# A change to a kernel

A Trainium2 kernel in raw Bass for eight cores. Each change is traced through the code before it is run; then its result is given, and at the end why.

## The reference

~~~python
import math
import jax, jax.numpy as jnp
from jax import lax
import numpy as np
D_MODEL = 2048
BATCH = 4
SEQ = 2048
DEPTH = 1
DA_HEADS = 8
DA_HEAD_DIM = 64
D_ATTN = DA_HEADS * 2 * DA_HEAD_DIM
ROPE_THETA = 500000.0
ROT_DIM = DA_HEAD_DIM // 4
Q_BLOCK = 128
D_CONV = 1024
CONV_WIDTH = 31
NORM_EPS = 1e-6
SUBLN_EPS = 1e-5
LN_EPS = 1e-5
SPLITS = (D_ATTN, D_ATTN, D_ATTN, D_ATTN, 2 * D_CONV, D_CONV, D_MODEL, D_MODEL)
D_IN = D_ATTN * 4 + 2 * D_CONV + D_CONV + 2 * D_MODEL
kernel_name = 'hybrid_diffattn_conformer_gated_merge'
def lambda_init_fn(layer):
    return 0.8 - 0.6 * math.exp(-0.3 * layer)
def rms_norm(x, w, eps):
    xf = x.astype(jnp.float32)
    y = xf * lax.rsqrt(jnp.mean(xf * xf, axis=-1, keepdims=True) + eps)
    return (y * w.astype(jnp.float32)).astype(x.dtype)
def layer_norm(x, g, b, eps):
    xf = x.astype(jnp.float32)
    mu = jnp.mean(xf, axis=-1, keepdims=True)
    xc = xf - mu
    var = jnp.mean(xc * xc, axis=-1, keepdims=True)
    y = xc * lax.rsqrt(var + eps) * g.astype(jnp.float32) + b.astype(jnp.float32)
    return y.astype(x.dtype)
def partial_rotary(x, positions):
    half = ROT_DIM // 2
    inv_freq = ROPE_THETA ** (-jnp.arange(0, ROT_DIM, 2, dtype=jnp.float32) / ROT_DIM)
    ang = positions.astype(jnp.float32)[:, None] * inv_freq[None, :]
    cos = jnp.cos(ang)[None, :, None, None, :]
    sin = jnp.sin(ang)[None, :, None, None, :]
    xf = x.astype(jnp.float32)
    x1 = xf[..., :half]
    x2 = xf[..., half:ROT_DIM]
    r1 = (x1 * cos - x2 * sin).astype(x.dtype)
    r2 = (x2 * cos + x1 * sin).astype(x.dtype)
    return jnp.concatenate([r1, r2, x[..., ROT_DIM:]], axis=-1)
def diff_attention(q, k, v, lam):
    B, S, H, _, d = q.shape
    nb = S // Q_BLOCK
    scale = d ** -0.5
    qb = q.reshape(B, nb, Q_BLOCK, H, 2, d).transpose(1, 0, 2, 3, 4, 5)
    kpos = jnp.arange(S)
    neg = jnp.finfo(jnp.float32).min
    def block(args):
        qblk, i = args
        s = jnp.einsum('bqhcd,bkhcd->bhcqk', qblk, k,
                       preferred_element_type=jnp.float32) * scale
        qpos = i * Q_BLOCK + jnp.arange(Q_BLOCK)
        mask = qpos[:, None] >= kpos[None, :]
        s = jnp.where(mask, s, neg)
        p = jax.nn.softmax(s, axis=-1)
        a = p[:, :, 0] - lam * p[:, :, 1]
        return jnp.einsum('bhqk,bkhe->bqhe', a.astype(v.dtype), v)
    o = lax.map(block, (qb, jnp.arange(nb)))
    return o.transpose(1, 0, 2, 3, 4).reshape(B, S, H, 2 * d)
def causal_depthwise_conv(u, w, b):
    c = u.shape[-1]
    y = lax.conv_general_dilated(
        u, w[:, None, :].astype(u.dtype), window_strides=(1,),
        padding=[(CONV_WIDTH - 1, 0)], dimension_numbers=('NWC', 'WIO', 'NWC'),
        feature_group_count=c)
    return y + b.astype(u.dtype)
def setup_inputs(seed: int = 0) -> dict:
    key = jax.random.key(seed)
    ks = jax.random.split(key, 20)
    f32 = jnp.float32
    L = DEPTH
    def nrm(k, shape, scale):
        return jax.random.normal(k, shape, f32) * scale
    return {
        'x': jax.random.normal(ks[0], (BATCH, SEQ, D_MODEL), f32),
        'norm_pre_w': 1.0 + nrm(ks[1], (L, D_MODEL), 0.01),
        'w_in': nrm(ks[2], (L, D_MODEL, D_IN), D_MODEL ** -0.5),
        'lambda_q1': nrm(ks[3], (L, DA_HEAD_DIM), 0.1),
        'lambda_k1': nrm(ks[4], (L, DA_HEAD_DIM), 0.1),
        'lambda_q2': nrm(ks[5], (L, DA_HEAD_DIM), 0.1),
        'lambda_k2': nrm(ks[6], (L, DA_HEAD_DIM), 0.1),
        'subln_w': 1.0 + nrm(ks[7], (L, 2 * DA_HEAD_DIM), 0.01),
        'w_o_attn': nrm(ks[8], (L, D_ATTN, D_MODEL), D_ATTN ** -0.5),
        'b_glu': nrm(ks[9], (L, 2 * D_CONV), 0.01),
        'w_dw': nrm(ks[10], (L, CONV_WIDTH, D_CONV), CONV_WIDTH ** -0.5),
        'b_dw': nrm(ks[11], (L, D_CONV), 0.01),
        'ln_g': 1.0 + nrm(ks[12], (L, D_CONV), 0.01),
        'ln_b': nrm(ks[13], (L, D_CONV), 0.01),
        'w_pw2': nrm(ks[14], (L, D_CONV, D_MODEL), D_CONV ** -0.5),
        'b_pw2': nrm(ks[15], (L, D_MODEL), 0.01),
        'w_out': nrm(ks[16], (L, D_MODEL, D_MODEL), D_MODEL ** -0.5),
        'norm_post_w': 1.0 + nrm(ks[17], (L, D_MODEL), 0.01),
    }
def reference(x, norm_pre_w, w_in, lambda_q1, lambda_k1, lambda_q2, lambda_k2, subln_w,
              w_o_attn, b_glu, w_dw, b_dw, ln_g, ln_b, w_pw2, b_pw2, w_out, norm_post_w):
    B, S, _ = x.shape
    positions = jnp.arange(S)
    split_points = [int(p) for p in np.cumsum(SPLITS)[:-1]]
    for l in range(DEPTH):
        h = rms_norm(x, norm_pre_w[l], NORM_EPS)
        proj = h @ w_in[l]
        q, k, v, z_a, u_glu, z_c, ga, gc = jnp.split(proj, split_points, axis=-1)
        q = partial_rotary(q.reshape(B, S, DA_HEADS, 2, DA_HEAD_DIM), positions)
        k = partial_rotary(k.reshape(B, S, DA_HEADS, 2, DA_HEAD_DIM), positions)
        v = v.reshape(B, S, DA_HEADS, 2 * DA_HEAD_DIM)
        lam_init = lambda_init_fn(l)
        lam = (jnp.exp(jnp.sum(lambda_q1[l].astype(jnp.float32) * lambda_k1[l].astype(jnp.float32)))
               - jnp.exp(jnp.sum(lambda_q2[l].astype(jnp.float32) * lambda_k2[l].astype(jnp.float32)))
               + lam_init)
        o = diff_attention(q, k, v, lam)
        o = rms_norm(o, subln_w[l], SUBLN_EPS) * (1.0 - lam_init)
        o = o.reshape(B, S, D_ATTN) * jax.nn.silu(z_a)
        y_attn = o @ w_o_attn[l]
        u = u_glu + b_glu[l]
        u = u[..., :D_CONV] * jax.nn.sigmoid(u[..., D_CONV:])
        u = causal_depthwise_conv(u, w_dw[l], b_dw[l])
        u = layer_norm(u, ln_g[l], ln_b[l], LN_EPS)
        u = jax.nn.silu(u) * jax.nn.silu(z_c)
        y_conv = u @ w_pw2[l] + b_pw2[l]
        m = jax.nn.sigmoid(ga) * y_attn + jax.nn.sigmoid(gc) * y_conv
        out = m @ w_out[l]
        x = x + rms_norm(out, norm_post_w[l], NORM_EPS)
    return x
~~~

## The kernel

This version passes the check below. Parts that the changes do not touch are left out, as marked.

~~~python
import math
from contextlib import ExitStack
import numpy as np
import ml_dtypes
import concourse.bass as bass
import concourse.mybir as mybir
from concourse.bass_utils import run_bass_kernel_spmd
F32 = mybir.dt.float32
BF16 = mybir.dt.bfloat16
I32 = mybir.dt.int32
AF = mybir.ActivationFunctionType
ALU = mybir.AluOpType
# ... lines 13 to 17 left out
C_Q, C_K, C_V, C_ZA, C_GLU, C_ZC, C_GA, C_GC = 0, 1024, 2048, 3072, 4096, 6144, 7168, 9216
# ... lines 19 to 23 left out
class Trk:
# ... lines 25 to 37 left out
    def _wait(self, e, key, val):
# ... lines 39 to 43 left out
        self.prog[e].append(('wait', key, val))
# ... lines 45 to 70 left out
    def op(self, e, fn, reads=(), writes=(), sig=True):
        self._deps(e, reads, writes)
        if sig:
            self.cnt[e] += 1
            tok = (e, self.cnt[e])
            if e == 'pe':
                self.pe_dirty = False
        else:
            tok = (e, self.cnt[e] + 1)
            if e == 'pe':
                self.pe_dirty = True
        self.prog[e].append(('op', fn, sig))
        self._record(tok, reads, writes)
        return tok
    def dma(self, e, out, in_, reads=(), writes=(), key=None):
        assert key is not None
# ... lines 87 to 89 left out
        self.dcnt[key] = self.dcnt.get(key, 0) + 16
        self.prog[e].append(('dma', (out, in_), key))
# ... lines 92 to 94 left out
    def handover(self, olds, news):
        best = {}
        for o in olds:
            tk = self.lastw.get(o)
            toks = list(self.readers.get(o, ()))
            if tk is not None:
                toks.append(tk)
            for k, v in toks:
                best[k] = max(best.get(k, 0), v)
        for n in news:
            merged = dict(best)
            for k, v in self.readers.get(n, ()):
                merged[k] = max(merged.get(k, 0), v)
            self.readers[n] = list(merged.items())
# ... lines 109 to 111 left out
    def check(self):
# ... lines 113 to 115 left out
        while progress:
            progress = False
            for e in self.ENG:
                p = self.prog[e]
                while ptr[e] < len(p):
                    it = p[ptr[e]]
                    if it[0] == 'wait':
                        if val.get(it[1], 0) < it[2]:
                            break
                    elif it[0] == 'op':
                        if it[2]:
                            val[e] = val.get(e, 0) + 1
                    else:
                        val[it[2]] = val.get(it[2], 0) + 16
# ... lines 130 to 147 left out
def emit(nc, half_d, progs):
    for t in progs:
        t.check()
    def run(e, eng):
        half = eng.value_load(half_d[0:1, 0:1])
        with eng.If(half < 1):
# ... lines 154 to 156 left out
    with nc.Block() as block:
        @block.tensor
        def _(eng):
            run('pe', eng)
        @block.scalar
        def _(eng):
            run('act', eng)
        @block.vector
        def _(eng):
            run('dve', eng)
        @block.gpsimd
        def _(eng):
            run('pool', eng)
        @block.sync
        def _(eng):
            run('sp', eng)
def panel_cols():
    def rng(c, n=256):
        return list(range(c, c + n))
    def dims(c, j):
        return [c + 64 * hc + 8 * jj + d for jj in (2 * j, 2 * j + 1) for hc in range(16) for d in range(8)]
# ... lines 178 to 191 stand in the diff
        self.half = half
        if half == 0:
            self.first, self.no, self.halo, self.nx = 0, 1152, 0, 0
            self.xg = ((0, 384), (384, 384), (768, 384))
            self.xtg = ()
            self.fg = ((0, 384), (384, 384), (768, 384))
            self.slots = ((0, 2), (2, 2), (4, 2), (6, 2), (8, 1))
            self.rate = 6
        else:
            self.first, self.no, self.halo, self.nx = 1152, 896, 32, 1152
# ... lines 202 to 213 left out
    def steps(self):
        out = []
        for si, (q0, nq) in enumerate(self.slots):
            t0 = self.first // 128 + q0
            lst = []
            if nq == 2:
                lst.append([(t0, 0, 256, 0, True), (t0 + 1, 128, 128, 256, True)])
                lst += [[(k, 0, 256, 0, False), (k + 1, 0, 256, 256, False)] for k in range(0, t0, 2)]
            else:
                r = t0 % 4
                ent = [(t0 - r + i, 0, 128, 128 * i, False) for i in range(r)] + [(t0, 0, 128, 128 * r, True)]
                lst.append(ent)
                lst += [[(k + i, 0, 128, 128 * i, False) for i in range(4)] for k in range(0, t0 - r, 4)]
            for n, ent in enumerate(lst):
                out.append((si, q0, nq, ent, n == 0, n == len(lst) - 1))
        return out
def build():
# ... lines 231 to 233 left out
    half_d = dram("half", [1, 1], I32)
# ... lines 235 to 249 left out
    with es:
        ps = es.enter_context(nc.psum_tensor("ps", [128, 4096], F32))[:, :]
# ... lines 252 to 254 left out
        for half in range(2):
            with ExitStack() as mem:
                t = Trk(nc, es, sem, dsem)
                program(nc, t, Half(half), io, ps, mem)
                progs.append(t)
        emit(nc, half_d, progs)
    return nc
class Bump:
    def __init__(self, base, at=0):
        self.base, self.at = base, at
    def bf(self, n):
        v = self.base[:, self.at // 2:self.at // 2 + n]
        self.at += 2 * n
        return v
# ... lines 269 to 275 left out
def program(nc, t, H, io, ps, mem):
    NO, NH, NU, NX, HALO, NT, NK = H.no, H.nh, H.nu, H.nx, H.halo, H.nt, H.nk
    XM, FM = max(n for _, n in H.xg), max(n for _, n in H.fg)
    NG = len(H.fg)
    KG = H.kg
    half = H.half
    def sb(name, cols, dt):
        return mem.enter_context(nc.sbuf_tensor("%s%d" % (name, half), [128, cols], dt))[:, :]
    hTo_a = sb("hTo", 16 * NH, BF16)
    hTx_a = sb("hTx", 16 * NX, BF16) if NX else None
    wring = sb("wring", 16384, BF16)
    zoz_a = sb("zoz", NT * 1024, BF16)
# ... lines 288 to 292 left out
    r1 = sb("r1", 48640 if half == 0 else 38336, BF16)
    hTo = hTo_a.rearrange("p (a n) -> p a n", a=16)
    hTx = hTx_a.rearrange("p (a n) -> p a n", a=16) if NX else None
    uT = uT_a.rearrange("p (c n) -> p c n", c=8)
    zoz = zoz_a.rearrange("p (i n) -> p i n", i=NT)
# ... lines 298 to 306 left out
    sublnw = cfs[:, CF_SUBLN:CF_SUBLN + 128]
# ... lines 308 to 312 left out
    rcol = small[:, 16:32]
# ... lines 314 to 322 left out
    def bank(b, n=512, off=0):
        return ps[:, 512 * b + off:512 * b + off + n]
# ... lines 325 to 328 left out
    Sx = m.f32(NX) if NX else None
    u4 = m.bf(4 * NU).rearrange("p (j n) -> p j n", j=4)
    xq_at = m.at
    wdg = [m.bf(1024).rearrange("p (k n) -> p k n", k=32) for k in range(2)]
# ... lines 333 to 336 left out
    m.at = max(m.at, mq.at)
# ... lines 338 to 341 left out
    zat = [mz.f32(512) for k in range(2)]
    assert mz.at <= m.at
    dg = [m.f32(128) for k in range(3)]
    Rx = m.f32(NX) if NX else None
# ... lines 346 to 351 left out
    assert mx.at <= m.at
    cw = m.f32(CW_N)
    w4v = cw[:, 0:256].rearrange("p (c k) -> p c k", c=8)
    lamv = cw[:, 256:512]
    m = Bump(r1)
    csb = m.f32(2 * FM)
    crs = m.f32(2 * FM)
    rp = [m.f32(2 * FM) for k in range(2)]
    kst = [m.bf(FM) for k in range(4)]
# ... lines 361 to 367 stand in the diff
    t0s = [m.f32(128) for k in range(2)]
    zt = [m.f32(FM) for k in range(2)]
    zs = m.f32(FM)
    m = Bump(r1)
    mT = m.bf(16 * NO).rearrange("p (a n) -> p a n", a=16)
    woutA = m.bf(16384).rearrange("p (a n) -> p a n", a=16)
    mo = Bump(zoz_a)
    sga, sgc, f1, f2 = (mo.f32(FM) for k in range(4))
    if NX:
        m2 = Bump(hTx_a)
        ozT = m2.bf(8 * NO).rearrange("p (h n) -> p h n", h=8)
        wopb = [m2.bf(4096).rearrange("p (w a n) -> p w a n", w=2, a=8) for k in range(2)]
    else:
        ozT = m.bf(8 * NO).rearrange("p (h n) -> p h n", h=8)
        wopb = [b.bf(4096).rearrange("p (w a n) -> p w a n", w=2, a=8) for b in (m, mo)]
    mi = Bump(zoz_a)
    xs.append(mi.f32(4 * XM))
# ... lines 385 to 387 left out
    xso = [mi.f32(4 * 280).rearrange("p (a n) -> p a n", a=4) for k in range(3)] if NX else []
    me = Bump(hTo_a)
    xr = [me.f32(D) for k in range(2)]
    ost = [me.f32(D), me.f32(D) if half == 0 else m.f32(D)]
    mu = Bump(uT_a)
    junkG = mu.bf(D)
    wvs = mu.f32(D)
    def load_panel(k, slot):
        dst = wring[:, 4096 * slot:4096 * (slot + 1)]
        for c in range(4):
            t.dma('pool', dst[:, 1024 * c:1024 * (c + 1)], io["wp"][k, :, 1024 * c:1024 * (c + 1)],
                  writes=[('W', slot, c)], key=('Wk', slot, c))
    loaded = set()
    def load_upto(k):
        for n in range(k + 1):
            if n < P_F and n not in loaded:
                loaded.add(n)
                load_panel(n, n % 4)
    def panel(k):
        load_upto(LAST.get(k, k + 3))
        slot = k % 4
        return (wring[:, 4096 * slot:4096 * (slot + 1)].rearrange("p (a n) -> p a n", a=16),
                [('W', slot, c) for c in range(4)])
# ... lines 411 to 416 left out
    def lam_setup():
        for k in range(2):
            lv = lamv[:, 128 * k:128 * k + 64]
            t.op('dve', lambda e, k=k, lv=lv: e.tensor_tensor(out=lv, in0=lv, in1=lamv[:, 128 * k + 64:128 * k + 128], op=ALU.mult),
# ... lines 421 to 426 left out
    def rsqrt_ops(out, src, n, scale, eps, rd, wr):
        v, ti, a, b = nt_v[:, 0:n], nt_i[:, 0:n], nt_a[:, 0:n], nt_b[:, 0:n]
        f = [lambda: t.op('dve', lambda e: e.tensor_scalar(out=v, in0=src, scalar1=scale, scalar2=eps, op0=ALU.mult, op1=ALU.add),
                          reads=rd + ['small'], writes=['nt_v']),
             lambda: t.op('dve', lambda e: e.tensor_scalar(out=ti.bitcast(I32), in0=v.bitcast(I32), scalar1=1, scalar2=None,
                                                           op0=ALU.logical_shift_right), reads=['nt_v', 'small'], writes=['nt_i']),
             lambda: t.op('dve', lambda e: e.tensor_scalar(out=b, in0=v, scalar1=-0.5, scalar2=None, op0=ALU.mult),
                          reads=['nt_v', 'small'], writes=['nt_b']),
             lambda: t.op('dve', lambda e: e.tensor_scalar(out=out.bitcast(I32), in0=ti.bitcast(I32), scalar1=-1.0, scalar2=float(0x5f3759df),
                                                           op0=ALU.mult, op1=ALU.add), reads=['nt_i', 'small'], writes=wr)]
        step = [lambda: t.op('dve', lambda e: e.tensor_tensor(out=a, in0=out, in1=out, op=ALU.mult), reads=wr + ['small'], writes=['nt_a']),
                lambda: t.op('dve', lambda e: e.tensor_tensor(out=a, in0=a, in1=b, op=ALU.mult), reads=['nt_a', 'nt_b'], writes=['nt_a']),
                lambda: t.op('dve', lambda e: e.scalar_tensor_tensor(out=out, in0=a, scalar=1.5, in1=out, op0=ALU.add, op1=ALU.mult),
# ... lines 440 to 445 left out
        at = (base + c) * D + 512 * n * q
# ... lines 447 to 455 left out
    def x_half(xv, nm, q, n, dst, hn):
        if q % 2 == 0:
            t.op('dve', lambda e: e.tensor_tensor(out=dst, in0=xv, in1=wpre[:, 4 * q:4 * q + 4].unsqueeze(2).to_broadcast([128, 4, n]), op=ALU.mult),
                 reads=[nm, 'cf'], writes=[hn])
        else:
            for a in range(4):
                t.op('act', lambda e, a=a: e.activation(out=dst[:, a, :], in_=xv[:, a, :], func=AF.Copy, scale=wpre[:, 4 * q + a:4 * q + a + 1]),
                     reads=[nm, 'cf'], writes=[hn])
    def x_sum(xv, nm, q, sv, sn):
# ... lines 465 to 500 left out
        for i, sv in enumerate(srcs):
# ... lines 502 to 537 left out
    def glu_mm(cc, g):
        w, rw = panel(P_GLU + cc)
# ... lines 540 to 542 left out
        for x in (1, 0):
            for dc in range(16):
                t.op('pe', lambda e, dc=dc, x=x: e.matmul(
                    bank(2 * par + x, n), lhsT=w[:, dc, 128 * x:128 * x + 128], rhs=hTo[:, dc, c:c + n],
                    start=(dc == 0), stop=(dc == 15)), reads=[rw[dc // 4], ('hTo', g, dc // 4)], writes=[('ps', 2 * par + x)], sig=(dc == 15))
    def glu_ev(cc, g):
# ... lines 549 to 553 left out
        t.op('dve', lambda e: e.tensor_tensor(out=tgv, in0=bank(2 * par + 1, n), in1=Rg, op=ALU.mult),
# ... lines 555 to 557 left out
        t.op('dve', lambda e: e.tensor_tensor(out=tav, in0=bank(2 * par, n), in1=Rg, op=ALU.mult),
             reads=[('ps', 2 * par), ('R1', g)], writes=[('ta', par)])
        t.op('dve', lambda e: e.scalar_tensor_tensor(out=uT[:, cc, u0:u0 + n], in0=tav, scalar=bglu[:, cc:cc + 1],
                                                     in1=tgv, op0=ALU.add, op1=ALU.mult),
# ... lines 562 to 570 left out
    def wd_build(cc):
        t.op('dve', lambda e: e.tensor_tensor(
            out=wdg[cc % 2], in0=p32.unsqueeze(1).to_broadcast([128, 32, 32]),
            in1=w4v[:, cc, :].unsqueeze(2).to_broadcast([128, 32, 32]), op=ALU.mult),
            reads=['cb', 'cw'], writes=[('wdg', cc % 2)])
    ccnt = [0]
    def conv(cc):
        rd = [('wdg', cc % 2)] + [('u4', i) for i in range(4)]
        for th, (c, n) in enumerate(H.fg):
            b = 4 + ccnt[0] % 2
            ccnt[0] += 1
            for q in range(8):
                for j in range(4):
                    t.op('pe', lambda e, q=q, j=j, c=c, n=n, b=b: e.matmul(
                        ps[32 * j:32 * j + 32, 512 * b:512 * b + n], lhsT=wdg[cc % 2][:, j * 8 + q, :],
                        rhs=u4[:, j, c + 1 + 4 * q:c + 1 + 4 * q + n], start=(q == 0), stop=(q == 7)),
                        reads=rd, writes=[('ps', b)], sig=(q == 7 and j == 3))
            hc = slice(c, c + n)
            yv = ysq[:, 0:n]
            t.op('act', lambda e, b=b, hc=hc, n=n: e.activation(out=yT[:, cc, hc], in_=bank(b, n), func=AF.Identity, bias=bdw[:, cc:cc + 1]),
# ... lines 591 to 602 left out
    all_s1 = [('s1', g) for g in range(NG)]
    all_s2 = [('s2', g) for g in range(NG)]
    def stats():
        for k, sv, nm in ((0, s1, 's1'), (1, s2, 's2')):
            for th, (c, n) in enumerate(H.fg):
                b = 2 + NG * k + th
                t.op('pe', lambda e, b=b, sv=sv, c=c, n=n: e.matmul(bank(b, n), lhsT=onesf, rhs=sv[:, c:c + n], start=True, stop=True),
                     reads=['onesf', (nm, th)], writes=[('ps', b)])
        def banks(b):
            return ps[:, 512 * b:512 * (b + NG)].rearrange("p (g n) -> p g n", g=NG)[:, :, 0:FM]
        def grp(v):
            return v.rearrange("p (g n) -> p g n", g=NG)
        t.op('act', lambda e: e.activation(out=grp(s1), in_=banks(2), func=AF.Copy), reads=[('ps', 2 + k) for k in range(NG)], writes=all_s1)
        t.op('dve', lambda e: e.tensor_tensor(out=s2, in0=s1, in1=s1, op=ALU.mult), reads=all_s1, writes=all_s2)
        t.op('dve', lambda e: e.tensor_tensor(out=grp(s2), in0=banks(2 + NG), in1=grp(s2), op=ALU.subtract),
             reads=[('ps', 2 + NG + k) for k in range(NG)] + all_s2, writes=all_s2)
# ... lines 619 to 621 left out
    def ln_epi(cc):
        yn = [('yT', cc, g) for g in range(NG)]
        t.op('dve', lambda e: e.tensor_tensor(out=yT[:, cc, :], in0=yT[:, cc, :], in1=s1, op=ALU.subtract), reads=yn + all_s1, writes=yn)
        t.op('dve', lambda e: e.tensor_tensor(out=yT[:, cc, :], in0=yT[:, cc, :], in1=s2, op=ALU.mult), reads=yn + all_s2, writes=yn)
        t.op('act', lambda e: e.activation(out=uT[:, cc, 32:NU], in_=yT[:, cc, :], func=AF.Silu, scale=lng[:, cc:cc + 1], bias=lnb[:, cc:cc + 1]),
             reads=yn + ['cf'], writes=[('uT', cc, g) for g in range(3)] + [('u2T', cc, g) for g in range(NG)])
    class Banks:
        def __init__(self, ids):
            self.ids, self.n = ids, 0
        def take(self):
            self.n += 1
            return self.ids[(self.n - 1) % len(self.ids)]
    def tok_tile(kt):
        if kt < NX // 128:
# ... lines 636 to 674 stand in the diff
    kcnt = [0]
    def moving(g):
        c, n, t0, own = KG[g]
        if own:
            return (lambda dc: hTo[:, dc, c:c + n]), own_res, R1[:, c:c + n], own_r
        return (lambda dc: hTx[:, dc, c:c + n]), oth_res, Rx[:, c:c + n], [('Rx', c // 384)]
    def chunk_mm(pk, ci, g, b):
        w, rw = panel(pk)
        get, rd, _, _ = moving(g)
        n = KG[g][1]
        for dc in range(16):
            t.op('pe', lambda e, dc=dc: e.matmul(bank(b, n), lhsT=w[:, dc, 128 * ci:128 * ci + 128], rhs=get(dc), start=(dc == 0), stop=(dc == 15)),
                 reads=[rw[dc // 4]] + rd, writes=[('ps', b)], sig=(dc == 15))
    def chunk_out(isq, j, g, fill):
# ... lines 689 to 691 left out
        at = t0 - H.first if isq else t0
        fill(kst[k][:, 0:n], ('kst', k))
        t.dma('sp', (qsw if isq else ksw)[j][:, :, at:at + n], kst[k][:, 0:n], reads=[('kst', k)],
              writes=[('qs' if isq else 'ks', j, g)], key=('kst', k))
    def kq_plain(pk, isq, jp, ci, g, banks):
        b = banks.take()
        chunk_mm(pk, ci, g, b)
        _, _, rv, rn = moving(g)
        n = KG[g][1]
        chunk_out(isq, 2 * jp + ci, g, lambda o, nm: t.op(
            'dve', lambda e: e.tensor_tensor(out=o, in0=bank(b, n), in1=rv, op=ALU.mult), reads=[('ps', b)] + rn, writes=[nm]))
# ... lines 703 to 707 left out
    def cs_scale(g):
        n = KG[g][1]
        _, _, rv, rn = moving(g)
        t.op('dve', lambda e: e.tensor_tensor(out=pair2(crs, n), in0=pair2(csb, n), in1=rv.unsqueeze(1).to_broadcast([128, 2, n]), op=ALU.mult),
             reads=['csb'] + rn, writes=['crs'])
    def kq_rope(pk, isq, g, banks):
        n = KG[g][1]
        bs = [banks.take(), banks.take()]
        for ci in range(2):
            chunk_mm(pk, ci, g, bs[ci])
        r = [pair2(rp[ci], n) for ci in range(2)]
        for ci in range(2):
            t.op('dve', lambda e, ci=ci: e.tensor_tensor(out=r[ci], in0=bank(bs[ci], n).unsqueeze(1).to_broadcast([128, 2, n]), in1=pair2(crs, n), op=ALU.mult),
                 reads=[('ps', bs[ci]), 'crs'], writes=[('rp', ci)])
        rd = [('rp', 0), ('rp', 1)]
        chunk_out(isq, 0, g, lambda o, nm: t.op('dve', lambda e: e.tensor_tensor(out=o, in0=r[0][:, 0, :], in1=r[1][:, 1, :], op=ALU.subtract),
                                                reads=rd, writes=[nm]))
        chunk_out(isq, 1, g, lambda o, nm: t.op('dve', lambda e: e.tensor_tensor(out=o, in0=r[1][:, 0, :], in1=r[0][:, 1, :], op=ALU.add),
                                                reads=rd, writes=[nm]))
    def load_head(h):
# ... lines 728 to 748 stand in the diff
        h, si, q0, nq, ent, first, last = pairs[n]
        hp = h % 2
        pb = 2 * (n % 2)
        et = ET[n % 3]
        rd = [('KT', hp), ('QT', hp)]
        for k, (kt, qo, qn, o, masked) in enumerate(ent):
            for c in range(2):
                t.op('pe', lambda e, kt=kt, qo=qo, qn=qn, o=o, c=c: e.matmul(
                    bank(pb + c, qn, o), lhsT=KT[hp][64 * c:64 * c + 64, 128 * kt:128 * kt + 128],
                    rhs=QT[hp][64 * c:64 * c + 64, 128 * q0 + qo:128 * q0 + qo + qn], start=True, stop=True),
                    reads=rd, writes=[('ps', pb + c)], sig=(k == len(ent) - 1 and c == 1))
        w = sum(x[2] for x in ent)
        src = ps[:, 512 * pb:512 * pb + 1024].rearrange("p (c n) -> p c n", c=2)[:, :, 0:w]
        t.op('act', lambda e: e.activation(out=et[:, :, 0:w], in_=src, func=AF.Exp, scale=0.125),
             reads=[('ps', pb), ('ps', pb + 1)], writes=[('ET', n % 3)])
        for kt, qo, qn, o, masked in ent:
            if masked:
                v = et[:, :, o:o + 128]
                t.op('dve', lambda e, v=v: e.tensor_tensor(out=v, in0=v, in1=tri.unsqueeze(1).to_broadcast([128, 2, 128]), op=ALU.mult),
# ... lines 768 to 774 stand in the diff
            begin = first and sub not in [y[1] for y in todo[:i]]
            final = last and sub not in [y[1] for y in todo[i + 1:]]
            for c in range(2):
                t.op('pe', lambda e, kt=kt, sub=sub, o=o, c=c, begin=begin, final=final: e.matmul(
                    bank(4 + sub, 129, 256 * c), lhsT=et[:, c, o:o + 128], rhs=VA[slot][:, kt, hl, 0:129],
                    start=(begin and c == 0), stop=(final and c == 1)),
                    reads=[('ET', n % 3), ('VA', slot, kt), ('Vone', slot)], writes=[('ps', 4 + sub)],
                    sig=c == 1 and (i == len(todo) - 1 or final))
        if last:
# ... lines 784 to 786 left out
    def run_late(n):
        for _ in range(min(n, len(late))):
            late.pop(0)[1]()
    def finalize(h, si, q0, nq):
# ... lines 791 to 798 left out
        f = [lambda: t.op('dve', lambda e: e.reciprocal(out=rs, in_=ac[:, :, :, 128]), reads=[an, 'small'], writes=[('rs', fk)]),
             lambda: t.op('dve', lambda e: e.tensor_scalar(out=rs[:, :, 1], in0=rs[:, :, 1], scalar1=neglam, scalar2=None, op0=ALU.mult),
                          reads=[('rs', fk), 'neglam'], writes=[('rs', fk)])]
        for sub in range(nq):
# ... lines 803 to 805 left out
            f += [lambda sub=sub: t.op('dve', lambda e: e.tensor_scalar(out=t0s[sub], in0=ac[:, sub, 0, 0:128], scalar1=rs[:, sub, 0:1],
                                                                        scalar2=None, op0=ALU.mult),
                                       reads=[an, ('rs', fk)], writes=[('t0s', sub)]),
                  lambda sub=sub, oi=oi, on=on: t.op('dve', lambda e: e.scalar_tensor_tensor(
                      out=oi, in0=ac[:, sub, 1, 0:128], scalar=rs[:, sub, 1:2], in1=t0s[sub], op0=ALU.mult, op1=ALU.add),
                      reads=[an, ('rs', fk), ('t0s', sub)], writes=[on]),
                  lambda sub=sub, oi=oi, on=on, i=i: t.op('dve', lambda e: e.scalar_tensor_tensor(
                      out=t0s[sub], in0=oi, scalar=1.0, in1=oi, op0=ALU.mult, op1=ALU.mult, accum_out=ssqh[:, h, i:i + 1]),
                      reads=[on, 'small'], writes=[('t0s', sub), ('ssqh', h, i)])]
        late.extend((fk, x) for x in f)
        if si == NS - 1:
            f = rsqrt_ops(rstdh[:, h, 0:NT], ssqh[:, h, 0:NT], NT, 1.0 / 128, 1e-5, [('ssqh', h, i) for i in range(NT)], [('rstdh', h)])
            def scaled(i):
                v = zoz[:, i, 128 * h:128 * h + 128]
                t.op('dve', lambda e: e.scalar_tensor_tensor(out=v, in0=ob[:, i, :], scalar=rstdh[:, h, i:i + 1], in1=v,
                                                             op0=ALU.mult, op1=ALU.mult),
                     reads=[('osb', h % 2, i), ('rstdh', h), ('oz', i, h)], writes=[('oz', i, h)])
# ... lines 823 to 839 left out
    def oz_turns(h, banks):
        def turn(i0, i1):
            assert h in oz_done
            b = banks.take()
            n = 128 * (i1 - i0)
            for i in range(i0, i1):
                t.op('pe', lambda e, i=i: e.transpose(out=bank_bf(b)[:, 128 * (i - i0):128 * (i - i0) + 128], in_=zoz[:, i, 128 * h:128 * h + 128],
                                                      identity=ident),
                     reads=[('oz', i, h), 'cb'], writes=[('ps', b)], sig=(i == i1 - 1))
            o = ozT[:, h, 128 * i0:128 * i1]
            if h % 2:
                t.op('act', lambda e: e.activation(out=o, in_=bank_bf(b)[:, 0:n], func=AF.Copy), reads=[('ps', b)], writes=[('ozT', h, i0)])
            else:
                t.op('dve', lambda e: e.tensor_copy(out=o, in_=bank_bf(b)[:, 0:n]), reads=[('ps', b)], writes=[('ozT', h, i0)])
        return [lambda i0=i0: turn(i0, min(i0 + 5, NT)) for i0 in range(0, NT, 5)]
    ozT_all = [('ozT', h, i0) for h in range(8) for i0 in range(0, NT, 5)]
    def zc_pieces(cc, g, banks):
        box = {}
        c0, n = H.fg[g]
        def pc(c):
            if c == 0:
                box['b'] = banks.take()
                box['w'], box['rw'] = panel(P_ZC[cc // 2])
            b, w = box['b'], box['w']
            get, rd, rv, rn = moving(g)
            for dc in range(4 * c, 4 * c + 4):
                t.op('pe', lambda e, dc=dc: e.matmul(bank(b, n), lhsT=w[:, dc, 128 * (cc % 2):128 * (cc % 2) + 128], rhs=get(dc),
                                                     start=(dc == 0), stop=(dc == 15)),
                     reads=[box['rw'][dc // 4]] + rd, writes=[('ps', b)], sig=(dc == 15))
            if c == 3:
                p = g % 2
                uv = uT[:, cc, 32 + c0:32 + c0 + n]
                zv, sv = zt[p][:, 0:n], zs[:, 0:n]
                t.op('dve', lambda e: e.tensor_tensor(out=zv, in0=bank(b, n), in1=rv, op=ALU.mult), reads=[('ps', b)] + rn, writes=[('zt', p)])
                t.op('act', lambda e: e.activation(out=sv, in_=zv, func=AF.Tanh, scale=0.5), reads=[('zt', p)], writes=['zs'])
                t.op('dve', lambda e: e.scalar_tensor_tensor(out=zv, in0=sv, scalar=1.0, in1=zv, op0=ALU.add, op1=ALU.mult),
                     reads=[('zt', p), 'zs'], writes=[('zt', p)])
                t.op('dve', lambda e: e.tensor_tensor(out=uv, in0=uv, in1=zv, op=ALU.mult),
                     reads=[('zt', p), ('u2T', cc, g)], writes=[('u2T', cc, g)])
        return [lambda c=c: pc(c) for c in range(4)]
# ... lines 880 to 891 left out
    load_upto(0)
    wait_for('sp', [('W', 0, 1)])
# ... lines 894 to 896 left out
    load_upto(2)
    for i in range(4):
        own_run(i)
    wait_for('sp', [('W', 2, 1)])
# ... lines 901 to 913 left out
    if NX:
# ... lines 915 to 934 left out
    t.handover([('xs', k) for k in range(7)], all_s1 + all_s2 + [('yT', cc, g) for cc in range(8) for g in range(NG)])
# ... lines 936 to 946 left out
    if NX:
# ... lines 948 to 967 left out
    for n, (cc, g) in enumerate((cc, g) for cc in range(3, 8) for g in range(3)):
# ... lines 969 to 972 left out
        for _ in range(2 if n in (2, 5, 8) else 1):
            if NX and nx[0] <= NP:
                oth_run()
    assert nx[0] == (17 if NX else 0)
    t.op('dve', lambda e: e.tensor_scalar(out=sublnw, in0=sublnw, scalar1=1.0 - LAM_INIT, scalar2=None, op0=ALU.mult),
         reads=['cf'], writes=['sublnw'])
    t.op('dve', lambda e: e.tensor_scalar(out=bpw2x, in0=bpw2, scalar1=2.0, scalar2=None, op0=ALU.mult),
         reads=['cf'], writes=['bpw2x'])
    if NX:
        oth_sums()
# ... lines 983 to 996 stand in the diff
        + [('dgx', k) for k in range(9)] + ['ysq', ('ta', 0), ('ta', 1), ('tg', 0), ('tg', 1), ('zat', 0), ('zat', 1), ('dg', 0), ('dg', 1), ('dg', 2)]
    lnbuf = all_s1 + all_s2 + [('yT', cc, g) for cc in range(8) for g in range(NG)]
    kqbuf = ['csb', 'crs', ('rp', 0), ('rp', 1)] + [('kst', k) for k in range(4)]
    t.handover(phase1, kqbuf)
    cs_load(0)
    stats()
    kb = Banks(list(range(8)))
    for g in range(len(KG)):
        cs_scale(g)
        if g + 1 < len(KG):
            cs_load(g + 1)
        kq_rope(P_K0, False, g, kb)
        if g == 0:
            stats_end()
        if g < NG:
            kq_rope(P_Q0, True, g, kb)
    plain = [(False, jp, ci, g) for jp in range(1, 4) for ci in range(2) for g in range(len(KG))] \
        + [(True, jp, ci, g) for jp in range(1, 4) for ci in range(2) for g in range(NG)]
    for n, (isq, jp, ci, g) in enumerate(plain):
        kq_plain((P_Q if isq else P_K) + jp - 1, isq, jp, ci, g, kb)
        if n % 4 == 1 and n // 4 < 8:
            ln_epi(n // 4)
    attbuf = [('KT', 0), ('KT', 1), ('QT', 0), ('QT', 1), ('Vone', 0), ('Vone', 1)] + [('VA', k, u) for k in range(2) for u in range(NK)] \
        + [('ET', k) for k in range(3)] + [('osb', p, i) for p in range(2) for i in range(NT)] + [('accs', 0), ('accs', 1)] \
        + [('t0s', 0), ('t0s', 1), ('zt', 0), ('zt', 1), 'zs']
    t.handover(phase1 + lnbuf + kqbuf + [('Rx', k) for k in range(3)], attbuf)
    load_head(0)
    load_head(1)
# ... lines 1025 to 1056 stand in the diff
        for w in weights:
            assert next(att) == w
            got += w
            upto = min(len(fill), int(round(len(fill) * got / total)))
            while done < upto:
                fill[done]()
                done += 1
        assert done == len(fill)
    for _ in att:
        raise AssertionError
# ... lines 1067 to 1073 left out
    def woutB_load(q4):
        t.dma('pool', wring[:, 4096 * q4:4096 * (q4 + 1)], io["wout"][4 + q4],
              writes=[('W', q4, c) for c in range(4)], key=('woutB', q4))
# ... lines 1077 to 1081 left out
    t.handover(attbuf, [('mT', n, g) for n in range(16) for g in range(NG)] + [('woutA', q) for q in range(4)] + [('ost', 1, 0), ('ost', 1, 1)])
    def f_begin():
        tb = Banks([6, 7, 4, 5])
        for h in (6, 7):
            for f in oz_turns(h, tb):
                f()
        t.handover([('oz', i, h) for i in range(NT) for h in range(8)], ['sga', 'sgc', 'f1', 'f2'] + ([] if NX else [('wop', 1)]))
        wop_load(1)
    it = 0
    for pi in range(8):
        sa, sc = (2 * pi) % 4, (2 * pi + 1) % 4
        wga = wring[:, 4096 * sa:4096 * (sa + 1)].rearrange("p (a n) -> p a n", a=16)
        wgc = wring[:, 4096 * sc:4096 * (sc + 1)].rearrange("p (a n) -> p a n", a=16)
        wsl = wopb[pi % 2]
        for ci in range(2):
            nch = pi * 2 + ci
            cs = slice(128 * ci, 128 * ci + 128)
            for tg, (c0, n) in enumerate(H.fg):
                b0 = 4 * (it % 2)
                it += 1
                o = [bank(b0 + k, n) for k in range(4)]
                for k, w, slot in ((0, wga, sa), (1, wgc, sc)):
                    for dc in range(16):
                        t.op('pe', lambda e, dc=dc, k=k, w=w, o=o, cs=cs, c0=c0, n=n: e.matmul(
                            o[k], lhsT=w[:, dc, cs], rhs=hTo[:, dc, HALO + c0:HALO + c0 + n], start=(dc == 0), stop=(dc == 15)),
                            reads=[('W', slot, dc // 4)] + own_res, writes=[('ps', b0 + k)], sig=(dc == 15))
                for fc in range(8):
                    t.op('pe', lambda e, fc=fc, o=o, wsl=wsl, cs=cs, c0=c0, n=n: e.matmul(
                        o[3], lhsT=wsl[:, 1, fc, cs], rhs=uT[:, fc, 32 + c0:32 + c0 + n], start=(fc == 0), stop=(fc == 7)),
                        reads=[('wop', pi % 2)] + [('u2T', c, tg) for c in range(8)], writes=[('ps', b0 + 3)], sig=(fc == 7))
                if it == 1:
                    f_begin()
                for fc in range(8):
                    t.op('pe', lambda e, fc=fc, o=o, wsl=wsl, cs=cs, c0=c0, n=n: e.matmul(
                        o[2], lhsT=wsl[:, 0, fc, cs], rhs=ozT[:, fc, c0:c0 + n], start=(fc == 0), stop=(fc == 7)),
                        reads=[('wop', pi % 2)] + ozT_all, writes=[('ps', b0 + 2)], sig=(fc == 7))
                Rg = R1[:, HALO + c0:HALO + c0 + n]
                for k, sg, nm in ((0, sga[:, 0:n], 'sga'), (1, sgc[:, 0:n], 'sgc')):
                    t.op('dve', lambda e, k=k, sg=sg, o=o, Rg=Rg: e.tensor_tensor(out=sg, in0=o[k], in1=Rg, op=ALU.mult),
# ... lines 1121 to 1123 left out
                t.op('dve', lambda e, o=o, f1v=f1v, sgav=sgav: e.tensor_tensor(out=f1v, in0=o[2], in1=sgav, op=ALU.mult),
                     reads=[('ps', b0 + 2), 'sga'], writes=['f1'])
                t.op('dve', lambda e, o=o, f2v=f2v, sgcv=sgcv, nch=nch: e.scalar_tensor_tensor(out=f2v, in0=o[3], scalar=bpw2x[:, nch:nch + 1], in1=sgcv,
                                                                                             op0=ALU.add, op1=ALU.mult),
                     reads=[('ps', b0 + 3), 'sgc', 'bpw2x'], writes=['f2'])
                t.op('dve', lambda e, nch=nch, c0=c0, n=n, f1v=f1v, f2v=f2v: e.scalar_tensor_tensor(
                    out=mT[:, nch, c0:c0 + n], in0=f2v, scalar=0.5, in1=f1v, op0=ALU.mult, op1=ALU.add),
# ... lines 1131 to 1143 left out
    woutB = wring.rearrange("p (a n) -> p a n", a=16)
    t.handover(own_res, [('xr', 0), ('xr', 1)] + [('ost', p, hh) for p in range(2 if half == 0 else 1) for hh in range(2)])
    t.handover([('u2T', c, g) for c in range(8) for g in range(NG)] + [('uT', c, g) for c in range(8) for g in range(3)], ['junkG', 'wvs'])
    def g_mm(i, npn):
        b = 4 * (i % 2) + npn
        c0 = (npn % 2) * 512
        mres = [('mT', tg) for tg, (c, n) in enumerate(H.fg) if c < 128 * i + 128 and c + n > 128 * i]
        for dc in range(16):
            wsrc = woutA if npn < 2 else woutB
            wres = [('woutA', dc // 4)] if npn < 2 else [('W', dc // 4, c) for c in range(4)]
            t.op('pe', lambda e, dc=dc, wsrc=wsrc: e.matmul(
                bank(b), lhsT=mT[:, dc, i * 128:(i + 1) * 128], rhs=wsrc[:, dc, c0:c0 + 512], start=(dc == 0), stop=(dc == 15)),
# ... lines 1156 to 1228 left out
def make_in_maps(inputs):
# ... lines 1230 to 1243 left out
    for core in range(8):
        b = core // 2
        H = Half(core % 2)
# ... lines 1247 to 1259 left out
def kernel(**inputs):
# ... lines 1261 to 1264 left out
    for core in range(8):
        H = Half(core % 2)
        out[core // 2, H.first:H.first + H.no] = np.asarray(res.results[core]["out"], np.float32)[0:H.no]
    return out
~~~

## The check

Each version is built for the chip and then run in the instruction-level simulator with its race detector on. The run must end, and the outputs must be finite and agree with the reference within bounds. A version can fail by a data race, a semaphore race, a deadlock, NaN or inf, wrong values, a read of memory that it has not written, or a refusal by the build. The simulator fills memory that was never written with NaN and refuses most reads of bytes that still belong to an earlier tile. The race detector takes semaphore waits and drains, with what follows from them, as order. Queue order serves between TensorE's matmuls and transposes, except in the row-tile case below; on another engine it does not order a compute instruction's write after an earlier compute instruction's read, whatever the distance. It also counts as data races, when nothing orders them, two engines on one PSUM bank and 32-partition quadrant, reads included; two matmuls from different row tiles of one tiling mode into one bank and quadrant; and two Pool instructions in which different Q7 cores both read or both write the same 16 partitions, the cores being counted from each operand's start partition. A wait on an engine's compute instruction covers its earlier compute instructions. Most reads of SBUF or PSUM bytes last written under another tensor's name are refused, padding included.

## Change 1, to the kernel above

~~~diff
--- before.py
+++ after.py
@@ -178,14 +178,14 @@
     p = [rng(C_GLU + 128 * c, 128) + rng(C_GLU + 1024 + 128 * c, 128) for c in range(8)]
     p += [rng(C_ZA + 256 * g) for g in range(4)]
     p += [dims(C_K, 0), dims(C_Q, 0)] + [dims(C_K, j) for j in range(1, 4)] + [dims(C_Q, j) for j in range(1, 4)]
-    p += [rng(C_V), rng(C_V + 256), rng(C_ZC), rng(C_V + 512), rng(C_V + 768), rng(C_ZC + 256), rng(C_ZC + 512), rng(C_ZC + 768)]
+    p += [rng(C_V + 256 * g) for g in range(4)] + [rng(C_ZC + 256 * g) for g in range(4)]
     for k in range(8):
         p += [rng(C_GA + 256 * k), rng(C_GC + 256 * k)]
     return p
 P_GLU, P_ZA, P_K0, P_Q0, P_K, P_Q, P_F = 0, 8, 12, 13, 14, 17, 28
-P_V = (20, 21, 23, 24)
-P_ZC = (22, 25, 26, 27)
-LAST = {0: 2, 1: 2, 2: 3, 12: 15, 13: 15}
+P_V = (20, 22)
+P_ZC = (24, 25, 26, 27)
+LAST = {0: 2, 1: 2, 2: 3, 12: 15, 13: 15, 8: 11, 10: 13, 20: 23, 22: 25}
 ND = 144
 class Half:
     def __init__(self, half):
@@ -361,7 +361,7 @@
     m = Bump(r1)
     KT = [m.bf(128 * NK) for k in range(2)]
     QT = [m.bf(NO) for k in range(2)]
-    VA = [m.bf(NK * 260).rearrange("p (m h e) -> p m h e", m=NK, h=2) for k in range(2)]
+    VA = [m.bf(NK * 520).rearrange("p (m h e) -> p m h e", m=NK, h=4) for k in range(2)]
     ET = [m.bf(1024).rearrange("p (c n) -> p c n", c=2) for k in range(3)]
     osb = [m.f32(128 * NT).rearrange("p (i n) -> p i n", i=NT) for k in range(2)]
     accs = [m.f32(520)[:, 0:516].rearrange("p (b c n) -> p b c n", b=2, c=2) for k in range(2)]
@@ -636,39 +636,38 @@
             return (lambda dc: hTx[:, dc, 128 * kt:128 * kt + 128]), oth_res
         c = HALO + 128 * kt - NX
         return (lambda dc: hTo[:, dc, c:c + 128]), own_res
-    def proj_chunks(pk, tiles, box, banks, evac):
+    def panel2(k):
+        load_upto(LAST[k])
+        slot = k % 4
+        v = wring[:, 4096 * slot:4096 * (slot + 2)].rearrange("p (s a n) -> p a s n", s=2, a=16)
+        return v, [[('W', slot, c), ('W', slot + 1, c)] for c in range(4)]
+    def proj_chunks(pk, kt, banks, evac):
+        box = {}
         def pc(c):
             if c == 0:
                 box['b'] = banks.take()
-                box['w'], box['rw'] = panel(pk)
+                box['w'], box['rw'] = panel2(pk)
             b, w = box['b'], box['w']
-            x = c // 2
-            get, rd = tok_tile(tiles[x])
-            for dc in range(8 * (c % 2), 8 * (c % 2) + 8):
-                t.op('pe', lambda e, dc=dc: e.matmul(bank(b, 256, 256 * x), lhsT=get(dc), rhs=w[:, dc, :], start=(dc == 0), stop=(dc == 15)),
-                     reads=[box['rw'][dc // 4]] + rd, writes=[('ps', b)], sig=(dc == 15 and x == len(tiles) - 1))
-            if c == 2 * len(tiles) - 1:
+            get, rd = tok_tile(kt)
+            for dc in range(4 * c, 4 * c + 4):
+                t.op('pe', lambda e, dc=dc: e.matmul(bank(b).rearrange("p (s n) -> p s n", s=2), lhsT=get(dc), rhs=w[:, dc, :, :],
+                                                     start=(dc == 0), stop=(dc == 15)),
+                     reads=box['rw'][dc // 4] + rd, writes=[('ps', b)], sig=(dc == 15))
+            if c == 3:
                 evac(b)
-        return [lambda c=c: pc(c) for c in range(2 * len(tiles))]
-    def units(n0, n1):
-        return [list(range(k, min(k + 2, n1))) for k in range(n0, n1, 2)]
+        return [lambda c=c: pc(c) for c in range(4)]
     zcnt = [0]
-    def za_unit(g, tiles, banks):
+    def za_unit(g, kt, banks):
         def evac(b):
             p = zcnt[0] % 2
             zcnt[0] += 1
-            k = len(tiles)
-            i0 = tiles[0] - NX // 128
-            for x in range(k):
-                t.op('act', lambda e, x=x: e.activation(out=zat[p][:, 256 * x:256 * x + 256], in_=bank(b, 256, 256 * x), func=AF.Silu,
-                                                        scale=rcol[:, tiles[x]:tiles[x] + 1]),
-                     reads=[('ps', b), 'rcolo'], writes=[('zat', p)])
+            i = kt - NX // 128
+            t.op('act', lambda e: e.activation(out=zat[p], in_=bank(b), func=AF.Silu, scale=rcol[:, kt:kt + 1]), reads=[('ps', b), 'rcolo'], writes=[('zat', p)])
             t.op('dve', lambda e: e.tensor_tensor(
-                out=zoz[:, i0:i0 + k, 256 * g:256 * g + 256].rearrange("p i (h n) -> p i h n", h=2),
-                in0=zat[p][:, 0:256 * k].rearrange("p (i h n) -> p i h n", i=k, h=2),
-                in1=sublnw.unsqueeze(1).unsqueeze(1).to_broadcast([128, k, 2, 128]), op=ALU.mult),
-                reads=[('zat', p), 'sublnw'], writes=[('oz', i0 + i, 2 * g + h) for i in range(k) for h in range(2)])
-        for f in proj_chunks(P_ZA + g, tiles, {}, banks, evac):
+                out=zoz[:, i, 512 * g:512 * g + 512].rearrange("p (h n) -> p h n", h=4), in0=zat[p].rearrange("p (h n) -> p h n", h=4),
+                in1=sublnw.unsqueeze(1).to_broadcast([128, 4, 128]), op=ALU.mult),
+                reads=[('zat', p), 'sublnw'], writes=[('oz', i, 4 * g + h) for h in range(4)])
+        for f in proj_chunks(P_ZA + 2 * g, kt, banks, evac):
             f()
     ksw = io["ks"].rearrange("h (c j d) n -> j (h c) d n", c=2, j=8, d=8)
     qsw = io["qs"].rearrange("h (c j d) n -> j (h c) d n", c=2, j=8, d=8)
@@ -728,21 +727,18 @@
         t.dma('sp', KT[h % 2], io["ks"][h, :, 0:128 * NK], reads=[('ks', j, g) for j in range(8) for g in range(len(KG))], writes=[('KT', h % 2)], key=('KT', h % 2))
         t.dma('sp', QT[h % 2], io["qs"][h, :, 0:NO], reads=[('qs', j, g) for j in range(8) for g in range(NG)], writes=[('QT', h % 2)], key=('QT', h % 2))
     vcnt = [0]
-    def v_unit(g, tiles, banks):
-        slot = g % 2
+    def v_unit(g, kt, banks):
         def evac(b):
             vcnt[0] += 1
-            for x, kt in enumerate(tiles):
-                sv = bank(b, 256, 256 * x).rearrange("p (h e) -> p h e", h=2)
-                dv = VA[slot][:, kt, :, 0:128]
-                rc = rcol[:, kt:kt + 1]
-                if vcnt[0] % 2:
-                    t.op('act', lambda e, sv=sv, dv=dv, rc=rc: e.activation(out=dv, in_=sv, func=AF.Copy, scale=rc),
-                         reads=[('ps', b), 'rcolo', 'rcolx'], writes=[('VA', slot, kt)])
-                else:
-                    t.op('dve', lambda e, sv=sv, dv=dv, rc=rc: e.tensor_scalar(out=dv, in0=sv, scalar1=rc, scalar2=None, op0=ALU.mult),
-                         reads=[('ps', b), 'rcolo', 'rcolx'], writes=[('VA', slot, kt)])
-        return proj_chunks(P_V[g], tiles, {}, banks, evac)
+            sv = bank(b).rearrange("p (h e) -> p h e", h=4)
+            dv = VA[g][:, kt, :, 0:128]
+            rc = rcol[:, kt:kt + 1]
+            if vcnt[0] % 2:
+                t.op('act', lambda e: e.activation(out=dv, in_=sv, func=AF.Copy, scale=rc), reads=[('ps', b), 'rcolo', 'rcolx'], writes=[('VA', g, kt)])
+            else:
+                t.op('dve', lambda e: e.tensor_scalar(out=dv, in0=sv, scalar1=rc, scalar2=None, op0=ALU.mult),
+                     reads=[('ps', b), 'rcolo', 'rcolx'], writes=[('VA', g, kt)])
+        return proj_chunks(P_V[g], kt, banks, evac)
     pairs = [(h,) + st for h in range(8) for st in H.steps()]
     NS = len(H.slots)
     def emit_qk(n):
@@ -768,7 +764,7 @@
                      reads=['cb', ('ET', n % 3)], writes=[('ET', n % 3)])
     def emit_pv(n):
         h, si, q0, nq, ent, first, last = pairs[n]
-        slot, hl = (h // 2) % 2, h % 2
+        slot, hl = h // 4, h % 4
         et = ET[n % 3]
         todo = [(kt, (qo + 128 * x) // 128, o + 128 * x) for kt, qo, qn, o, masked in ent for x in range(qn // 128)]
         for i, (kt, sub, o) in enumerate(todo):
@@ -983,14 +979,13 @@
     t.handover([('xso', k) for k in range(3)] + [('xs', 7)], [('oz', i, h) for i in range(NT) for h in range(8)])
     t.handover([('ta', 0), ('ta', 1), ('tg', 0), ('tg', 1)], [('zat', 0), ('zat', 1)])
     zb = Banks([0, 1, 2, 3])
-    own_units = units(NX // 128, NK)
-    zu = [(g, u) for g in range(4) for u in own_units]
+    zu = [(g, u) for g in range(2) for u in range(NX // 128, NK)]
     for n, (g, u) in enumerate(zu):
-        if n in (3, 8, 13):
+        if n in (2, 6, 10):
             next_conv()
-        if NX and n == 14:
+        if NX and n == 12:
             oth_factors()
-        if NX and n == 15:
+        if NX and n == 13:
             oth_spread()
         za_unit(g, u, zb)
     phase1 = [('So', k) for k in range(3)] + [('Sx', k) for k in range(5)] + [('u4', i) for i in range(4)] + [('wdg', 0), ('wdg', 1)] \
@@ -1025,32 +1020,29 @@
     lam_setup()
     for k in range(2):
         t.op('dve', lambda e, k=k: e.memset(VA[k][:, :, :, 128:130], 1.0), writes=[('Vone', k)])
-    for u in units(0, NK):
-        for f in v_unit(0, u, kb):
+    for kt in range(NK):
+        for f in v_unit(0, kt, kb):
             f()
     att = att_stream()
     fb = Banks([6, 7])
     per = len(pairs) // 4
     for g in range(4):
         fill = []
-        zcu = [(cc, k) for cc in ((0,), (1,), (2,), (3, 4, 5, 6, 7))[g] for k in range(NG)]
-        if g == 1:
-            for cc, k in zcu:
-                fill += zc_pieces(cc, k, fb)
-        if g < 3:
-            for u in units(0, NK):
-                fill += v_unit(g + 1, u, fb)
-        else:
+        chunks = ((0, 1), (), (2, 3), (4, 5, 6, 7))[g] if half == 0 else ((), (), (0, 1, 2), (3, 4, 5, 6, 7))[g]
+        zcu = [(cc, k) for cc in chunks for k in range(NG)]
+        if g < 2:
+            for kt in range(NK // 2 * g, NK if g else NK // 2):
+                fill += v_unit(1, kt, fb)
+        if g == 3:
             t.handover(oth_res + lnbuf + ['cw', ('lj', 0), ('lj', 1)], ozT_all + [('wop', 0)] + ([('wop', 1)] if NX else []))
-        if g != 1:
-            turns = [f for h in range(6) for f in oz_turns(h, fb)]
-            for n, (cc, k) in enumerate(zcu):
-                fill += zc_pieces(cc, k, fb)
-                if g == 3 and n >= 2:
-                    left = len(zcu) - n
-                    for _ in range(-(-len(turns) // left)):
-                        fill.append(turns.pop(0))
-            assert g < 3 or not turns
+        turns = [f for h in range(6) for f in oz_turns(h, fb)]
+        for n, (cc, k) in enumerate(zcu):
+            fill += zc_pieces(cc, k, fb)
+            if g == 3 and n >= 2:
+                left = len(zcu) - n
+                for _ in range(-(-len(turns) // left)):
+                    fill.append(turns.pop(0))
+        assert g < 3 or not turns
         weights = [1.0 for pr in pairs[per * g:per * g + per] for y in range(2 if pr[6] else 1)]
         total = sum(weights[:-3])
         done, got = 0, 0.0
~~~

### Trace

1. Hunks in the diff's order.
 - Panel order: V's four panels become 20..23 and ZC's become 24..27; `P_V = (20, 22)`, `P_ZC = (24, 25, 26, 27)`; `LAST` gains 8, 10, 20 and 22. This touches `wring` slots 0..3.
 - `VA` grows from 260 to 520 elements per key tile (r1).
 - `panel2` and `proj_chunks`: one 512-column matmul group per token tile over two ring slots; `za_unit` writes 512 columns of `zoz`.
 - `v_unit`: `VA[g]` now holds four heads.
 - `emit_pv`: `slot, hl = h // 4, h % 4`.
 - ZA loop: two groups by single tiles; the conv and `oth_*` call positions move.
 - Attention fill: V group 0 before the loop, V group 1 split over g = 0 and 1; ZC chunks are redistributed, differently per half.

2. Panel columns. The list runs 8 GLU, 4 ZA, 2 rope, 6 plain, so V starts at 20. Panel 20 holds V columns 0..255, 21 holds 256..511, 22 and 23 the rest; ZC panel 24 + cc//2 holds chunk cc at `128 * (cc % 2)`. The names agree with the list.

3. `panel2(k)`: slot = 20 % 4 = 0 or 22 % 4 = 2; ZA gives 8 % 4 = 0 and 10 % 4 = 2. `wring[:, 4096 * slot:4096 * (slot + 2)]` stays within 16384. The view `"p (s a n) -> p a s n"` gives `w[:, dc, :, :]` as [128, 2, 256], with a step of 4096 elements along the partition, which is legal in a later dim. The output `bank(b)` viewed as [128, 2, 256] is 512 fp32, which is 2 KiB. The Trainium skill's PSUM page allows one matmul one bank of 512 fp32, so this fits. One accumulation group fills the bank, so `start` at dc 0 clears no neighbouring group's bits. Reads name both slots' part c = dc // 4. Closed.

4. Does `VA` still fit in r1? In bf16 elements for half 1 (NK = 16, NO = 896, NT = 7): KT 4096, QT 1792, VA 2·16·520 = 16640, ET 3072, osb 3584, accs 2080, t0s 512, sum 31776. `zt` and `zs` add 6·FM; FM is left out, but about 320 gives about 33700 of 38336. For half 0 (NK = 9): 2304 + 2304 + 9360 + 3072 + 4608 + 2080 + 512 + 1536 + 768 = 26544 of 48640. There is space. `cw`, with `lamv`, is read in `lam_setup` after the handover; its offset depends on left-out lines. It is carved after the phase 1 buffers, so an overlap cannot be shown from the printed lines.

5. V bytes. `VA[g][:, kt, :, 0:128]` is [128, 4, 128] and matches `sv`. Columns 128:130 come from the memset named `('Vone', k)`. PV reads `VA[slot][:, kt, hl, 0:129]` with slot h // 4: heads 0..3 use slot 0, heads 4..7 slot 1. Names `('VA', k, u)` for k in 0..1 and u below NK are all in `attbuf`. V group 0 is emitted before the loop. V group 1 covers tiles 0..NK//2 − 1 at g = 0 and the rest at g = 1: for half 0 0..3 and 4..8, for half 1 0..7 and 8..15. Heads 4 and 5 belong to g = 2, so the writes are emitted before their PV. Closed as to naming and timing.

6. ZA loop. Half 0: 18 units; half 1: 7 tiles × 2 = 14 units, so n = 12 and 13 exist for `oth_factors` and `oth_spread`, and n = 2, 6, 10 keep three conv calls. `zat` holds 512 fp32, equal to one bank. `zoz[:, i, 512 * g:...]` covers heads 4g..4g+3. Closed.

7. Ring before attention. A load of n overwrites panel n − 4, and must be emitted after that panel's last use. `panel2(8)` loads to 11, over 7 at most. `panel2(10)` loads 12 and 13 over 8 and 9, whose units (g = 0) are all emitted. Panel 12 loads 14 and 15 over 10 and 11, done. Panels 14..19 load 17..22, over 13..18 in turn, each finished. `panel2(20)` loads 23 over 19, done. `panel2(22)` loads 24 and 25 over 20 and 21; V group 0 is complete by then. Closed.

8. Ring during attention: can a ZC panel be opened while V panels 22 and 23 are still needed? For half 0, g = 0 has `chunks = (0, 1)`. Its `fill` is `v_unit(1, kt, fb)` for kt = 0..3, followed by `zc_pieces(cc, k, fb)` for cc 0 and 1. The first ZC piece calls `panel(P_ZC[0])`, which is `panel(24)`. There `load_upto(LAST.get(k, k + 3))` finds no entry 24 in `LAST`, so it loads up to 27. `P_F` is 28, so 26 and 27 qualify and are not yet in `loaded`. `load_panel(26, 2)` and `load_panel(27, 3)` overwrite slots 2 and 3, the home of panels 22 and 23.

9. Are 22 and 23 used afterwards? `assert done == len(fill)` makes every g = 0 piece run before g = 1. At g = 1 half 0 emits `v_unit(1, kt, fb)` for kt = 4..8. Each calls `panel2(22)`: `load_upto(25)` finds everything in `loaded` and reloads nothing, and the view is slots 2 and 3. Their contents are now ZC columns 512..1023.

10. Does the tracker turn this into a race or a hang? The DMA's `writes=[('W', slot, c)]` depends on the earlier V readers, and the later matmuls read `('W', 2, c)` and `('W', 3, c)`, so they wait for loads 26 and 27. Every access is ordered, and the bytes are written under `wring`. The tracker knows slots, not panel numbers, so no printed line refuses it.

11. Effect. On the even cores, `VA[1][:, 4..8]` holds h·w_zc rather than h·w_v: key positions 512..1151 for heads 4..7, half of the heads. Queries from position 512 on attend to those values. `finalize` squares and normalises each head row, so the wrong direction keeps full size; it then passes through `w_o_attn` and `w_out` into about 640 of each 1152 output rows. The values stay finite, and the error is a sizeable part of the attention branch.

12. Half 1: `chunks` is empty for g = 0 and 1, and ZC begins at g = 2, after kt = 15 of V group 1. `panel(24)` then evicts finished panels. That half is sound here.

13. The rest. At g = 3, half 0 has 12 ZC units and 6·2 = 12 transpose turns; from n = 2 they are popped two, two, then at most two per unit until none is left, so `assert g < 3 or not turns` holds. Half 1 has 15 units and 12 turns, also emptied. ZC chunks 2..7 open panels 25..27, whose default loads are bounded by P_F, so nothing further is evicted through `load_upto`.

14. Weighing. The layout that could not be fully formed (`cw`) is at most a possibility. The eviction in steps 8 and 9 follows from emission order alone, so it occurs on every schedule, and its synchronization is complete. The forecast is a run that ends with finite but wrong outputs on the half 0 cores.

Verdict before the run: it gives wrong values (chance of passing: 4 in 100).

### Result

The version gave wrong values.

~~~text
output 0 (4, 2048, 2048): relative error 1.832e-01 (under 2e-2 is asked for); farthest at (3, 1005, 348): -1.8152258396148682 for 1.339179277420044
~~~

## Trying a fix

Steps 8 and 9 found this: in half 0 `panel(24)` loads panels 26 and 27 over 22 and 23, which `v_unit` still reads at g = 1. The message's relative error 1.832e-01 is finite, and its farthest row, 1005, lies among the first half's queries from 512 on.

~~~diff
--- before.py
+++ after.py
@@ -186,5 +186,5 @@
 P_V = (20, 22)
 P_ZC = (24, 25, 26, 27)
-LAST = {0: 2, 1: 2, 2: 3, 12: 15, 13: 15, 8: 11, 10: 13, 20: 23, 22: 25}
+LAST = {0: 2, 1: 2, 2: 3, 12: 15, 13: 15, 8: 11, 10: 13, 20: 23, 22: 25, 24: 25}
 ND = 144
 class Half:
~~~

`panel(24)` now stops at 25, already loaded by `panel2(22)`, so slots 2 and 3 keep panels 22 and 23 through g = 1. In both halves `panel(25)` is first called at g = 2, after the last V piece, and its default loads 26 and 27 before chunks 4 to 7 need them. Buffers, banks and piece counts stay as they are. The remaining risk is a second value fault or a `cw` overlap in left-out offsets, hidden by the first; that is small. Chance of passing: 93 in 100.

The patched version passed the check.

The run confirms that with panel 24's prefetch held to 25 the outputs agree, in the check only, as no chip ran it. The patch cures the fault and adds no wait of its own. It gives up panel 24's look-ahead: panels 26 and 27 are requested at g = 2, by `panel(25)`, in half 1 too. The new V and ZC order and the wider `VA` stay. The printed lines show no second fault that needs mending. The feared `cw` overlap did not appear.

## Why change 1 failed

A ring panel may be replaced only after its last use has been emitted. The rule comes from `n % 4` in `load_upto` and from the tracker, which names slots and not panels.

Before the change the panel order followed the order of use: V group 1 (21) and then ZC panel 22 at g = 0, V group 2 (23) at g = 1. A prefetch three ahead therefore landed on a finished panel. A chip would compute the same wrong products as the failing run, since the instructions themselves name the overwritten bytes (not run).

The trace in hindsight. The forecast was right. Steps 8 and 9 decided it, and they hold. Recounted: 9 tiles, 4 before and 5 after; 12 ZC units and 12 turns at g = 3 for half 0; 31776 elements before `zt` for half 1.

Step 7 leaves out one load: `panel(14)` also loads panel 16, over panel 12, which is finished by then, so its conclusion stands.

One count is likely off: step 13's 15 units for half 1 take NG as 3, but that half's `fg` is left out. `stats` pairs `grp(s1)`, cut into NG equal parts, with banks of width FM, and 896 columns do not divide by 3. This points to NG = 2 and FM = 448, so 10 units; the 12 turns still run out, and 31776 + 6·448 = 34464 still fits in 38336.

Step 4 guessed FM for half 1 and left the offset of `cw` open; the patched version passed, so no overlap there showed. Step 11's estimate of a sizeable error is borne out by the first run.

To carry over. When a change reorders users of a prefetching weight ring, find for each panel the first call whose prefetch evicts it, and check that every use of that panel is emitted earlier, separately for each half's schedule.
